# A change to a kernel

A Trainium2 kernel in raw Bass. Each change is traced through the code before it is run; then its result is given, and at the end why.

## The inputs

From the reference program:

~~~python
D_MODEL = 1024
BATCH = 1
SEQ = 512
DEPTH = 2
GRID_W = 64
Q_BLOCK = 128
N_BRANCHES = 4
BRANCH_WIDTH = 256
A_Q_HEADS = 4
A_KV_HEADS = 2
A_HEAD_DIM = 64
ROPE_THETA = 10000.0
SSM_HEADS = 4
SSM_HEAD_DIM = 64
SSM_GROUPS = 2
SSM_STATE = 128
SSM_CONV = 5
SSM_CHUNK = 128
DIFF_HEADS = 4
DIFF_QK_DIM = 32
DIFF_V_DIM = 64
REL_BUCKETS = 32
REL_MAX_DIST = 128
SGU_GROUPS = 4
SGU_GROUP_DIM = 64
SGU_CHUNK = 128
N_EXPERTS = 16
EC_CAPACITY = 2
D_FF_EXPERT = 1024
PLE_DIM = 256
EPS = 1e-6
IN_SIZES = (
    A_Q_HEADS * A_HEAD_DIM, A_KV_HEADS * A_HEAD_DIM, A_KV_HEADS * A_HEAD_DIM,
    SSM_HEADS * SSM_HEAD_DIM, SSM_HEADS * SSM_HEAD_DIM,
    SSM_GROUPS * SSM_STATE, SSM_GROUPS * SSM_STATE, SSM_HEADS, SSM_HEADS,
    DIFF_HEADS * 2 * DIFF_QK_DIM, DIFF_HEADS * 2 * DIFF_QK_DIM, DIFF_HEADS * DIFF_V_DIM,
    2 * SGU_GROUPS * SGU_GROUP_DIM,
)
IN_WIDTH = sum(IN_SIZES)
CONV_CH = SSM_HEADS * SSM_HEAD_DIM + 2 * SSM_GROUPS * SSM_STATE
N_MIXERS = 2
def setup_inputs(seed=0):
    out = dict(first_inputs(seed))
    for name, value in second_inputs(seed + 1).items():
        if name != "x":
            out[name + "_2"] = value
    return out
def setup_inputs(seed=0):
    import zlib
    import numpy as np
    out = dict(_drawn_inputs(seed))
    spreads = {}
    factors = {'g_qnorm': 6.839, 'g_knorm': 6.635, 'd_skip': 2.954, 'g_ple': 3.607, 'ffn_conv_b_2': 2.77}
    for name, (base, spread) in spreads.items():
        noise = np.random.default_rng([zlib.crc32(name.encode()), seed]).standard_normal(out[name].shape)
        drawn = base * np.exp(spread * noise) if base else spread * noise
        out[name] = __import__('jax').numpy.asarray(drawn.astype(out[name].dtype))
    for name, factor in factors.items():
        out[name] = (out[name] * factor).astype(out[name].dtype)
    return out
~~~

## The kernel

This version passes the check below. Parts that the changes do not touch are left out, as marked.

~~~python
import math
from contextlib import ExitStack, contextmanager
import concourse.bass as bass
import numpy as np
from concourse import mybir
F32 = mybir.dt.float32
F32R = mybir.dt.float32r
ALU = mybir.AluOpType
ACT = mybir.ActivationFunctionType
AXX = mybir.AxisListType.X
P = 128
S = 512
D = 1024
TB = S // P
KT = D // P
# ... lines 16 to 18 left out
REL_W = 1024
# ... lines 20 to 36 left out
class Signal:
    def __init__(self, nc, ctx, name):
        self.sem = ctx.enter_context(nc.semaphore(name))
        self.base = 0
        self.made = 0
    def inc(self):
        self.made += 1
        return self.sem, 1
# ... lines 45 to 47 left out
    def ge(self, n):
        return self.sem, self.base + n
    def own(self):
        return self.sem, self.made
class Order:
    def __init__(self, eng, done):
        self.eng, self.done = eng, done
# ... lines 55 to 57 left out
class Signals:
    def __init__(self, nc, ctx):
        self.nc, self.ctx, self.all, self.free = nc, ctx, {}, []
# ... lines 61 to 80 left out
class Tile:
    def __init__(self, srcs, groups, needs=None, pre_act=None, pre_dve=None):
        self.srcs, self.groups, self.needs, self.pre_act, self.pre_dve = srcs, groups, needs, pre_act, pre_dve
        self.elems = elements(srcs)
class Group:
    def __init__(self, steps, n, act=None, dve=None):
        self.steps, self.n, self.act, self.dve, self.needs = steps, n, act, dve, None
class Ring:
    def __init__(self, v, ctx, size, raw_slots, at=None):
        nc, sig = v.nc, v.sig
        def sb(name, i, dt):
            if at is None:
                return ctx.enter_context(nc.sbuf_tensor(v.name(f"{name}{i}"), [P, size], dt))
            n = {"w_raw": 0, "w_hi": raw_slots, "w_lo": raw_slots + 2}[name] + i
            return nc.alloc_sbuf_tensor_at(v.name(f"{name}{i}"), [P, size], dt, offset=at + n * size * 4)
        self.RAW = raw_slots
        self.raw = [sb("w_raw", i, F32) for i in range(raw_slots)]
        self.w_hi, self.w_lo = [sb("w_hi", i, F32R) for i in range(2)], [sb("w_lo", i, F32R) for i in range(2)]
        self.loaded = [sig(f"w_loaded{i}") for i in range(raw_slots)]
        self.hi_made, self.lo_made = sig("w_hi_made"), sig("w_lo_made")
        self.hi_start, self.lo_start = self.hi_made.made, self.lo_made.made
        self.tiles, self.due, self.elems, self.summed = 0, {}, {}, {}
        self.highs = self.rests = 0
    def hi_ready(self, n):
        return self.hi_made.sem, self.hi_start + n + 1
    def lo_ready(self, n):
        return self.lo_made.sem, self.lo_start + n + 1
    def load(self, sp, n, srcs):
# ... lines 109 to 113 left out
        for at, src in srcs:
            k, c = src.shape[1:]
            sp.dma_start(self.raw[n % self.RAW][:, at:at + k * c].rearrange("p (k c) -> p k c", k=k), src).then_inc(*s.dma())
        self.due[n], self.elems[n] = s.made, elements(srcs)
    def high(self, act, n):
# ... lines 119 to 121 left out
        act.wait_ge(self.loaded[n % self.RAW].sem, self.due[n])
        if n >= 2:
            act.wait_ge(*self.summed[n - 2])
        e = self.elems[n]
        act.activation(self.w_hi[n % 2][:, 0:e], self.raw[n % self.RAW][:, 0:e], ACT.Copy).then_inc(*self.hi_made.inc())
    def rest(self, dve, n):
        if n < self.rests:
            return
        self.rests = n + 1
        dve.wait_ge(*self.hi_ready(n))
        e = self.elems[n]
# ... lines 133 to 139 stand in the diff
        self.n0 = self.ring.tiles
        self.ring.tiles += len(tiles)
        self.first, self.flat = [], []
        for t in tiles:
            self.first.append(len(self.flat))
            self.flat += t.groups
        self.first.append(len(self.flat))
        summed = sig("group_summed")
        for n in range(len(tiles)):
            self.ring.summed[self.n0 + n] = summed.sem, summed.base + self.first[n + 1]
# ... lines 150 to 156 stand in the diff
        self.act_n, self.dve_n = [], []
        a = d = 0
        for g in self.flat:
            a += g.act is not None
            d += g.dve is not None
# ... lines 162 to 172 left out
    def first_high(self, act):
        self.ring.high(act, self.n0)
    def first_rest(self, dve):
        self.ring.rest(dve, self.n0)
    def run(self, pool=None, after_load=None, side=None, lead=None, tail=None, following=()):
        v, tiles, first, flat, ring, n0 = self.v, self.tiles, self.first, self.flat, self.ring, self.n0
# ... lines 179 to 184 stand in the diff
                of_w = isinstance(st[0], int)
                if of_w:
                    st = hi[:, st[0]:st[0] + st[1]], lo[:, st[0]:st[0] + st[1]]
                if isinstance(mv[0], int):
                    mv = hi[:, mv[0]:mv[0] + mv[1]], lo[:, mv[0]:mv[0] + mv[1]]
                yield st, mv, of_w
        with nc.Block() as block:
# ... lines 192 to 208 left out
            def _(act):
# ... lines 210 to 213 left out
                for n, t in enumerate(tiles):
# ... lines 215 to 220 left out
                    for i, g in enumerate(t.groups):
                        if g.act:
                            act.wait_ge(*summed.ge(first[n] + i + 1))
                            g.act(act, self.bank[first[n] + i]).then_inc(*act_took.inc())
# ... lines 225 to 231 left out
            def _(dve):
# ... lines 233 to 235 left out
                ring.rest(dve, n0)
                for n, t in enumerate(tiles):
                    if lead and n == lead.tile:
                        lead.dve_main(dve)
                    late = n == count - 1 and len(t.groups) > 4
                    if (n + 1 < count or following) and not late:
# ... lines 242 to 247 stand in the diff
                            dve.wait_ge(*summed.ge(k + 1))
                            if act_n[k]:
                                dve.wait_ge(*act_took.ge(act_n[k]))
# ... lines 251 to 256 stand in the diff
                            ring.rest(dve, n0 + n + 1)
            def bank_free(pe, k):
                b = self.before[k]
                if b is not None:
                    if act_n[b]:
# ... lines 262 to 269 stand in the diff
                last = []
                for kt in range(KT):
                    pe.wait_ge(*lead.hi_done.ge(kt + 1))
                    for out, steps in groups:
# ... lines 274 to 279 stand in the diff
                        st, mv, of_w = steps[kt]
                        ins = pe.matmul(out, st[not of_w], mv[of_w], start=False, stop=(kt == KT - 1))
                        if kt == KT - 1:
                            last.append(ins)
                for i, ins in enumerate(last):
                    ins.then_inc(*summed.inc())
            @block.tensor
            def _(pe):
                if lead:
                    lead.pe_start(pe)
                for n, t in enumerate(tiles):
                    if lead and n == lead.tile:
                        lead.pe_before_tile(pe)
# ... lines 293 to 300 stand in the diff
                            if tail:
                                tail.tail_pe(pe, k)
                        continue
                    for i, g in enumerate(t.groups):
                        k = first[n] + i
                        bank_free(pe, k)
# ... lines 307 to 315 left out
                        last.then_inc(*summed.inc())
                        if side:
                            side.pe(pe, k)
                        if lead and n < lead.tile:
                            lead.pe_during(pe, i)
                        if tail:
# ... lines 322 to 328 stand in the diff
        self.v, self.gains, self.sq, self.bank = v, gains, sq, v.ps[7]
        self.squares, self.gathered, self.summed, self.rms, self.rstd, self.rows, self.scaled, self.hi_done, self.lo_done = (
            sig(n) for n in Norm.SIGNALS)
        self.squares_before, self.gathered_before = self.squares.made, self.gathered.made
        self.kt_of = {}
        if dense:
            took = v.sig("dve_took")
            self.kt_of = {k: kt for kt, k in enumerate(groups)}
            self.adds = [(took.sem, took.base + dense.dve_n[k]) for k in groups]
    SIGNALS = ("x_squares", "squares_gathered", "squares_summed", "rms_ready", "rstd_ready", "rstd_rows", "h_scaled", "norm_hi", "norm_lo")
    def added(self, kt):
        return self.adds[kt]
    def squared(self, n):
        return self.squares.sem, self.squares_before + n
    def gathered_to(self, n):
        return self.gathered.sem, self.gathered_before + n
    def square(self, act, kt):
        act.wait_ge(*self.added(kt))
        act.activation(self.sq[:, kt, :], self.v.x[:, kt, :], ACT.Square).then_inc(*self.squares.inc())
    def gather_squares(self, eng):
        for kt in range(1, 6):
# ... lines 350 to 352 left out
            eng.tensor_tensor(self.sq[:, 0, :], self.sq[:, 0, :], self.sq[:, kt, :], ALU.add).then_inc(*self.gathered.inc())
    def sums(self, pe):
        pe.wait_ge(*self.gathered_to(5))
        for n, kt in enumerate((0, 6, 7)):
            if n:
                pe.wait_ge(*self.squared(kt + 1))
            for tb in range(TB):
                last = pe.matmul(self.bank[:, tb:tb + 1], self.sq[:, kt, tb * P:(tb + 1) * P], self.v.ones[:, 0:1], start=(n == 0 and tb == 0), stop=(n == 2 and tb == TB - 1))
        last.then_inc(*self.summed.inc())
    def root_table(self, act):
        act.activation(self.v.unused[:], self.v.ones[:, 0:TB], ACT.Sqrt)
    def root(self, act):
        act.wait_ge(*self.summed.ge(1))
        act.activation(self.v.rms[:], self.bank[:, 0:TB], ACT.Sqrt, scale=1.0 / D, bias=self.v.eps[:, 0:1]).then_inc(*self.rms.inc())
    def reciprocal(self, dve):
        dve.wait_ge(*self.rms.ge(1))
        dve.reciprocal(self.v.rstd[:], self.v.rms[:]).then_inc(*self.rstd.inc())
    def spread_to(self, pe, bank, per_token):
        for tb in range(TB):
            last = pe.matmul(bank[:, tb * P:(tb + 1) * P], per_token[:, tb:tb + 1].to_broadcast([P, P]), self.v.ident[:], start=True, stop=True)
        last.then_inc(*self.rows.inc())
    def spread(self, pe):
        pe.wait_ge(*self.rstd.ge(1))
        self.spread_to(pe, self.bank, self.v.rstd)
    def scale(self, dve):
        v = self.v
        dve.wait_ge(*self.rows.ge(1))
        for kt in range(KT):
            dve.scalar_tensor_tensor(out=v.h_plain[:, kt, :], in0=v.x[:, kt, :], scalar=self.gains[:, kt:kt + 1], in1=self.bank[:],
                                     op0=ALU.mult, op1=ALU.mult).then_inc(*self.scaled.inc())
    def low(self, dve):
        v = self.v
        for kt in range(KT):
            dve.wait_ge(*self.hi_done.ge(kt + 1))
            dve.tensor_tensor(v.h_lo[:, kt, :], v.h_plain[:, kt, :], v.h_hi[:, kt, :].bitcast(F32), ALU.subtract).then_inc(*self.lo_done.inc())
    def tail_act(self, act, k):
        kt = self.kt_of.get(k)
        if kt is not None and kt < KT - 1:
            self.square(act, kt)
        elif kt == KT - 1:
# ... lines 393 to 398 stand in the diff
        pass
    def pe_start(self, pe):
        pass
    def act_start(self, act):
        self.square(act, KT - 1)
        self.root(act)
    def dve_start(self, dve):
        self.reciprocal(dve)
    def pe_before_tile(self, pe):
        self.sums(pe)
        self.spread(pe)
    def act_main(self, act):
        v = self.v
        for kt in range(KT):
            act.wait_ge(*self.scaled.ge(kt + 1))
            act.activation(v.h_hi[:, kt, :], v.h_plain[:, kt, :], ACT.Copy).then_inc(*self.hi_done.inc())
# ... lines 415 to 420 stand in the diff
        self.gained = v.sig("router_gained")
    def gain_router(self, dve):
        v = self.v
        dve.tensor_tensor(v.w_router[:], v.w_router[:], self.gains.unsqueeze(2).to_broadcast([P, KT, 16]), ALU.mult).then_inc(*self.gained.inc())
# ... lines 425 to 430 left out
    def tail_pe(self, pe, k):
        kt = self.kt_of.get(k)
        if kt == 1:
            pe.wait_ge(*self.gained.ge(1))
        if kt:
            pe.wait_ge(*self.added(kt - 1))
            self.logits(pe, kt - 1)
    def gather_squares(self, eng):
        for kt in range(1, 7):
# ... lines 440 to 442 left out
            eng.tensor_tensor(self.sq[:, 0, :], self.sq[:, 0, :], self.sq[:, kt, :], ALU.add).then_inc(*self.gathered.inc())
    def sums(self, pe):
        for n, kt in enumerate((0, 7)):
            pe.wait_ge(*(self.squared(kt + 1) if n else self.gathered_to(6)))
            for tb in range(TB):
                last = pe.matmul(self.bank[:, tb:tb + 1], self.sq[:, kt, tb * P:(tb + 1) * P], self.v.ones[:, 0:1], start=(n == 0 and tb == 0), stop=(n == 1 and tb == TB - 1))
        last.then_inc(*self.summed.inc())
class StartNorm(Norm):
    def added(self, kt):
        return self.loaded[kt // 2]
    def gather_squares(self, dve):
        for kt in range(1, KT):
# ... lines 455 to 458 left out
    def sums(self, pe):
        pe.wait_ge(*self.gathered_to(KT - 1))
        for tb in range(TB):
            last = pe.matmul(self.bank[:, tb:tb + 1], self.sq[:, 0, tb * P:(tb + 1) * P], self.v.ones[:, 0:1], start=(tb == 0), stop=(tb == TB - 1))
        last.then_inc(*self.summed.inc())
    def act_start(self, act):
        pass
    def dve_start(self, dve):
        pass
    def pe_before_tile(self, pe):
        self.spread_to(pe, self.bank, self.v.rstd)
    def act_main(self, act):
        v = self.v
        super().act_main(act)
        for i in range(2):
            act.activation(v.rel_wide[:, i * S:(i + 1) * S], v.ps[3 + i][:], ACT.Copy).then_inc(*v.sig("rel_copied").inc())
class DoubleNorm(Norm):
    def __init__(self, v, turn, gains, sq, dense, groups):
        super().__init__(v, turn, gains, sq, dense, groups)
        self.second_sum, self.x_gained, self.pair_order = v.sig("second_sum"), v.sig("x_gained"), v.sig("double_norm_order")
# ... lines 479 to 485 left out
        kt = self.kt_of.get(k)
# ... lines 487 to 492 left out
    def act_start(self, act):
        v = self.v
        self.square(act, KT - 1)
        act.wait_ge(*self.summed.ge(1))
        act.activation(v.rms[:], self.sum_of(0), ACT.Sqrt, scale=1.0 / D, bias=v.eps[:, 0:1]).then_inc(*self.rms.inc())
        act.wait_ge(*self.second_sum.ge(1))
        act.activation(v.rms2[:], v.rstd2[:], ACT.Sqrt, scale=1.0 / D, bias=v.eps[:, 0:1]).then_inc(*self.rms.inc())
    def dve_start(self, dve):
        v = self.v
        order = Order(dve, self.pair_order)
        dve.wait_ge(*self.rms.ge(1))
        order(dve.reciprocal(v.rstd[:], v.rms[:]))
        order(dve.tensor_tensor(v.rstd2[:], v.rstd[:], v.rstd[:], ALU.mult))
        dve.tensor_tensor(v.rstd2[:], v.rstd2[:], self.sum_of(1), ALU.mult).then_inc(*self.second_sum.inc())
        dve.wait_ge(*self.rms.ge(2))
        order(dve.reciprocal(v.rstd2[:], v.rms2[:]))
        dve.tensor_tensor(v.rstd2[:], v.rstd2[:], v.rstd[:], ALU.mult).then_inc(*self.rstd.inc())
    def pe_before_tile(self, pe):
        self.part(pe, KT - 1).then_inc(*self.summed.inc())
        pe.wait_ge(*self.rstd.ge(1))
        self.spread_to(pe, self.bank, self.v.rstd2)
        self.spread_to(pe, self.v.ps[6], self.v.rstd)
# ... lines 515 to 517 left out
        for kt in kts:
# ... lines 519 to 521 left out
    nc, sig = v.nc, v.sig
# ... lines 523 to 544 left out
def h_slices(v, kt, c0=0, n=S):
# ... lines 546 to 558 left out
def out_tiles(v, w, a_hi, a_lo, kts=KT, needs=None):
    tiles = []
    for c in range(D // 256):
        groups = [Group([((kt * 256 + b * P, P), (a_hi[:, kt, :], a_lo[:, kt, :])) for kt in range(kts)], S, None, add_to_x(v, 2 * c + b)) for b in range(2)]
        tiles.append(Tile([(0, w_rows(w, c * 256, 256, kt=kts))], groups, needs=needs if c == 0 else None))
    return tiles
def k_part_tile(v, w, g, halves, needs):
    groups = [Group([((b * D + kt * P, P), halves[b]) for b in range(2)], S, None, add_to_x(v, kt)) for kt in range(KT)]
    return Tile([(0, w_rows(w, 0, D, k0=g * 256, kt=2))], groups, needs=needs)
class SmallValues:
    def __init__(self, v, layer):
        self.v, self.layer = v, slice(layer, layer + 1)
        self.cols_loaded, self.prods, self.exps = v.sig("cols_loaded"), v.sig("lambda_sums"), v.sig("lambda_exps")
# ... lines 572 to 579 left out
        tiles[2].pre_dve, tiles[3].pre_act, tiles[4].pre_dve = self.dve_sums, self.act, self.dve_lambda
# ... lines 581 to 597 left out
        at = COLS["conv_w"][0]
# ... lines 599 to 605 left out
def start_stage(v, norm, x_loaded):
    nc, sig = v.nc, v.sig
    W, K = REL_W, 1024
    v.rel_scratch = nc.dram_tensor("rel_scratch", [4, P * W], F32, kind="Internal").ap()
    def place(name, shape, at):
        return nc.alloc_sbuf_tensor_at(name, shape, F32, offset=v.layer_base + at)
    v.rel_wide, onehot, table = place("rel_wide", [P, W], 84 * K), place("bucket_onehot", [32, W], 64 * K), place("rel_table", [32, P], 68 * K)
    tables, loaded, early, made = sig("rel_tables_loaded"), sig("constants_loaded"), sig("norm_constants_loaded"), sig("rel_made")
    gain_squares = sig("gain_squares")
    with nc.Block() as block:
        @block.sync
        def _(sp):
            for i in range(4):
                sp.dma_start(v.x[:, 2 * i:2 * i + 2, :], v.io["x_t"].rearrange("(k p) t -> p k t", p=P)[:, 2 * i:2 * i + 2, :]).then_inc(*x_loaded[i].dma())
            first, second = mixer_first(v)
# ... lines 621 to 656 left out
class MixerWork:
# ... lines 658 to 663 left out
    def __init__(self, v):
        nc, sig = v.nc, v.sig
        K = 1024
        def place(name, shape, at, dt=F32):
            return nc.alloc_sbuf_tensor_at(v.name(name), shape, dt, offset=v.layer_base + at)
        self.v, self.sig = v, sig
# ... lines 670 to 699 left out
        self.sq = [place("squares0", [P, S], 6 * K), place("squares1", [P, S], z_at), place("squares2", [P, S], z_at + 2 * K)]
        self.pair_sq = [self.sq[0], self.kf]
        self.x_tok, self.b_tok = place("x_tok", [P, TB, 256], e_at), place("b_tok", [P, TB, 256], e_at + 4 * K)
        at = e_at + 8 * K
# ... lines 704 to 706 left out
        self.steps = [place(f"decay_steps{i}", [P, TB, P], at + 12 * K + 2 * K * i) for i in range(2)]
# ... lines 708 to 761 left out
        for j, at in enumerate(self.SSM):
# ... lines 763 to 765 left out
        for j, at in enumerate(self.SSM):
# ... lines 767 to 814 left out
        for k, at in enumerate(self.CONV):
# ... lines 816 to 822 left out
        for j, at in enumerate(self.SSM):
# ... lines 824 to 840 left out
        for u, (at, norm, _, _, _) in enumerate(self.DIFF):
            if at == slot:
                self.diff_maxima(dve, u)
        for u, (at, norm, _, _, _) in enumerate(self.DIFF):
            if norm == slot:
                self.diff_normalise(dve, u)
        for u, (at, norm, _, _, out) in enumerate(self.GQA):
# ... lines 848 to 872 left out
        for j, at in enumerate(self.SSM):
            if slot == at + 6:
                self.ssm_off(dve, j)
        for j, at in enumerate(self.SSM):
# ... lines 877 to 880 left out
        for j, at in enumerate(self.SSM):
# ... lines 882 to 888 left out
        sig = self.sig
# ... lines 890 to 909 left out
        summed, logs, rstd = (self.sig(name + s) for s in ("_summed", "_logs", "_rstd"))
# ... lines 911 to 1235 left out
        at = 4 * d + 2 * g
# ... lines 1237 to 1369 left out
def mixer(v, lead, turn):
    nc, sig, layer = v.nc, v.sig, v.layer
# ... lines 1372 to 1395 left out
    tiles = [features(CU, [gelu_to(m.uv[:, b, :]) for b in range(2)]), features(CV, [gelu_to(m.uv[:, 2 + b, :]) for b in range(2)]),
             features(CDQ, [scaled_query(b) for b in range(2)]), features(CDK, [copy_to(m.dk[:, b, :]) for b in range(2)]),
             Tile([(0, w_rows(w_in, CDV, 256))], [tokens_out(v, tb, 256, 256, copy_to(m.dval[:, tb, :])) for tb in range(TB)]),
             features(CQ, [copy_to(m.q[:, b, :]) for b in range(2)]),
             Tile([(0, w_rows(w_in, CKV, 256))], [features_out(v, 0, 256, copy_to(m.kf[:]))] + [
                 Group([(h_slices(v, kt, tb * P, P), (kt * 256 + P, P)) for kt in range(KT)], P, copy_to(m.val[:, tb, :])) for tb in range(TB)])]
# ... lines 1402 to 1404 left out
    tiles.append(features(CZ, [(z_tanh(b), z_gate(b)) for b in range(2)]))
# ... lines 1406 to 1450 left out
        first = n - (len(tiles) - 3)
# ... lines 1452 to 1459 left out
    dense = Dense(v, None, tiles, banks=v.ps[0:2], ring=v.ring)
    m.dense = dense
    tiles[-4].needs = sig("dve_took").ge(gate_adds)
    for t, n in ((12, 3), (20, 2), (28, 0), (36, 1)):
        tiles[t].groups[1].needs = {3: sig("sgu_lo"), 2: sig("diff_lo"), 0: sig("gqa_taken"), 1: sig("y_lo")}[n].ge(2)
    after = RouterNorm(v, turn, v.gain("g_moe"), v.h_plain, dense, range(len(dense.flat) - KT, len(dense.flat)))
    tiles[6].pre_dve = after.gain_router
    dense.run(after_load=side_loads, side=m, pool=m.pool, lead=lead, tail=after)
    return loads, after
def expert_ring(v):
    nc = v.nc
    size = 4 * D * 4
    K = 1024
# ... lines 1473 to 1475 left out
class ExpertLoads:
    NT, RING, EARLY = 12, 9, 4
    def __init__(self, v):
        self.v, self.ring = v, expert_ring(v)
        self.landed, self.first_landed = v.expert_landed, v.expert_first_landed
        self.first_tile = None
# ... lines 1482 to 1495 left out
def moe(v, loads, norm, small):
    nc, sig = v.nc, v.sig
# ... lines 1498 to 1501 left out
    ctx = ExitStack()
# ... lines 1503 to 1506 left out
    with ctx:
        def sb(name, shape, dt=F32):
            return ctx.enter_context(nc.sbuf_tensor(v.name(name), shape, dt))
# ... lines 1510 to 1546 left out
        with nc.Block() as block:
# ... lines 1548 to 1601 left out
            def vector_pair(dve, i):
# ... lines 1603 to 1606 left out
                for h in range(2):
                    dve.wait_ge(*at(g_act, i, h + 1))
                    dve.wait_ge(*(at(front, i, 2) if h == 0 else at(used, i, 8)))
                    rows = in_blocks(act_sb[:, h, :])
# ... lines 1611 to 1658 left out
            def tensor_router(pe):
                def turn(n):
# ... lines 1661 to 1793 left out
        small.added = lambda kt: at(sc_taken, NP - 1, kt + 1)
# ... lines 1795 to 1797 left out
class PleStart(Norm):
    tile = 1
    def __init__(self, v, turn):
        super().__init__(v, turn, v.gain("g_ple"), v.h_plain)
        nc, K = v.nc, 1024
        def place(name, shape, at, dt=F32):
            return nc.alloc_sbuf_tensor_at(v.name(name), shape, dt, offset=v.layer_base + at * K)
        self.p_t, self.p_hi, self.p_lo = place("p_t", [P, 2, S], 4), place("p_hi", [P, 2, S], 8, F32R), place("p_lo", [P, 2, S], 12, F32R)
        self.loaded, self.p_high = v.sig("p_loaded"), v.sig("p_hi_made")
        w_ple = v.io["w_ple"][v.layer, :, :].rearrange("a k n -> (a k) n")
        self.first = [[(0, w_rows(w_ple, 0, D, kt=2))]]
    def added(self, kt):
        raise NotImplementedError
# ... lines 1811 to 1831 left out
    def pe_before_tile(self, pe):
        pass
    def act_start(self, act):
        for kt in range(KT):
            self.square(act, kt)
        self.root_table(act)
# ... lines 1838 to 1840 left out
    def dve_start(self, dve):
        self.add(dve)
# ... lines 1843 to 1854 left out
def ple(v, lead, turn, following, next_norm):
    nc, sig, layer = v.nc, v.sig, v.layer
    def place(name, shape, at):
        return nc.alloc_sbuf_tensor_at(v.name(name), shape, F32, offset=v.layer_base + at * 1024)
    products, sq = place("p_products", [P, KT, S], 16), place("ple_squares", [P, KT, S], 50)
# ... lines 1860 to 1867 left out
    tiles = [Tile(lead.first[0], [Group([((kc * D + kt * P, P), (lead.p_hi[:, kc, :], lead.p_lo[:, kc, :])) for kc in range(2)], S, copy_to(products[:, kt, :]))
                                  for kt in range(KT)])]
# ... lines 1870 to 1872 left out
    dense = Dense(v, None, tiles, banks=v.ps[0:7], ring=v.ring)
    after = next_norm(sq, dense, range(KT, 2 * KT))
    loads = late_values(v)
    if v.next_small:
        v.next_small.wire(tiles)
        loads = v.next_small.load_at
    dense.run(lead=lead, tail=after, following=following, after_load=loads)
# ... lines 1880 to 1886 stand in the diff
    c = v.col2
    w_up, w_down = v.io["ffn_w_up_2"][layer], v.io["ffn_w_down_2"][layer]
    with ExitStack() as ctx:
        def sb(name, dt=F32):
            return ctx.enter_context(nc.sbuf_tensor(v.name(name), [P, S], dt))
# ... lines 1892 to 1896 left out
        steps = FB // 2
# ... lines 1898 to 1907 left out
        for s in range(steps):
# ... lines 1909 to 1925 left out
            def pre_act(act, s=s, i=i):
# ... lines 1927 to 1929 left out
                for b in range(2):
                    act.activation(y_hi[i][b][:], vacc[i][b][:], ACT.Copy).then_inc(*hi_done.inc())
            def pre_dve(dve, s=s, i=i):
                for b in range(2):
                    dve.wait_ge(*hi_done.ge(2 * s + b + 1))
                    dve.tensor_tensor(y_lo[i][b][:], vacc[i][b][:], y_hi[i][b][:].bitcast(F32), ALU.subtract).then_inc(*lo_done.inc())
            downs.append(k_part_tile(v, w_down, s, [(y_hi[i][b][:], y_lo[i][b][:]) for b in range(2)], (lo_done.sem, lo_done.base + 2 * s + 2)))
# ... lines 1937 to 1953 left out
            group += 8 if kind == "d" else 2
        tiles = [{"g": gates, "v": vals, "d": downs}[kind][s] for kind, s in order]
        for n, (kind, s) in enumerate(order):
# ... lines 1957 to 1963 stand in the diff
    def __init__(self, v, ctx, dense_done):
        nc, sig = v.nc, v.sig
        def sb(name, shape, dt=F32):
            return ctx.enter_context(nc.sbuf_tensor(v.name(name), shape, dt))
# ... lines 1968 to 1972 left out
        self.rows = [self.all_rows[:, 4 * i:4 * i + 4, :] for i in two]
# ... lines 1974 to 2053 left out
    def turn(self, pe, u):
# ... lines 2055 to 2061 left out
    def copies(self, act, u):
# ... lines 2063 to 2065 left out
        for j in range(2):
            act.wait_ge(*self.probs_turned.ge(2 * u + j + 1))
            act.activation(self.turned[u % 2][j][:, 0:nk, :], self.t_ps[j][:, 0:nk * P].rearrange("p (k q) -> p k q", q=P), ACT.Copy).then_inc(*self.copied.inc())
# ... lines 2069 to 2081 left out
    def take_high(self, act, u):
        act.wait_ge(*self.pv_done.ge(u + 1))
        act.activation(self.o_hi[:, u // 4, :], self.o_ps[:], ACT.Copy).then_inc(*self.hi_taken.inc())
    def take_low(self, dve, u):
        n = u // 4
        dve.wait_ge(*self.hi_taken.ge(n + 1))
# ... lines 2088 to 2094 stand in the diff
    c = v.col2
    scratch = nc.dram_tensor("forget_scratch", [H, S], F32, kind="Internal").ap()
    with ExitStack() as ctx:
        tiles = []
        a = ForgettingAttention(v, ctx, lambda n: dense.act_done(n))
        t = [ctx.enter_context(nc.sbuf_tensor(v.name(f"f_tmp{i}"), [H, S], F32)) for i in range(3)]
# ... lines 2101 to 2117 left out
        def forget_sums(dve):
            dve.wait_ge(*dense.act_done(1))
# ... lines 2120 to 2140 left out
        def gain(kts, more=None):
            def rows(dve):
# ... lines 2143 to 2146 left out
        tiles[1].pre_act, tiles[1].pre_dve = constants_r, gain(range(0, 4))
        tiles[2].pre_act, tiles[2].pre_dve = forget_logs, gain(range(4, 8), forget_sums)
        tiles[3].needs, tiles[4].needs = lead.x_gained.ge(8), constants.ge(2)
        for g in range(4):
            tiles.append(k_part_tile(v, w_out, g, [(a.o_hi[:, 2 * g + b, :], a.o_lo[:, 2 * g + b, :]) for b in range(2)], a.lo_taken.ge(2 * g + 2)))
        def forget_rows(sp, n):
# ... lines 2153 to 2157 left out
            if n >= 4 and (n - 4) % 3 == 0 and g < 4:
                if g >= 2:
                    sp.wait_ge(*a.maxed.ge(16 * (g - 1)))
                for i in range(4):
# ... lines 2162 to 2168 stand in the diff
    C, NCH = 64, 8
    def __init__(self, v, ctx, dense_done):
        nc, sig = v.nc, v.sig
        def sb(name, shape, dt=F32):
            return ctx.enter_context(nc.sbuf_tensor(v.name(name), shape, dt))
# ... lines 2174 to 2194 left out
    def steps(self, slot):
# ... lines 2196 to 2252 left out
    def sums(self, dve, g):
        for i in range(2):
            h = 2 * g + i
            b = self.b_sum[:, i, :]
            dve.wait_ge(*self.log_ok.ge(h + 1))
            self.order(dve, dve.tensor_tensor_scan(b, self.v.chunk_mask[:], b, 0.0, ALU.mult, ALU.add))
            bv = b.rearrange("p (n c) -> p n c", c=self.C)
            if g >= 1:
                dve.wait_ge(*self.kt_ok.ge(h - 1))
            dve.tensor_tensor(self.eend[i][:].rearrange("p (n c) -> p n c", c=self.C), bv[:, :, self.C - 1:self.C].to_broadcast([P, self.NCH, self.C]),
                              bv, ALU.subtract).then_inc(*self.b_ok.inc())
            self.order(dve, dve.tensor_scalar(self.f[:, i, :], self.f[:, i, :], -1.0, 1.0, ALU.mult, ALU.add))
# ... lines 2265 to 2273 left out
    def operands(self, dve, g):
        for i in range(2):
            h = 2 * g + i
            dve.wait_ge(*self.e_ok.ge(3 * h + 3))
            self.order(dve, dve.tensor_copy(self.decay[:, i, :], self.eb[i][:].rearrange("p (n c) -> p n c", c=self.C)[:, :, self.C - 1]))
            dve.tensor_tensor(self.enb[i][:], self.enb[i][:], self.f[:, i, :], ALU.mult)
            dve.tensor_tensor(self.eend[i][:], self.eend[i][:], self.f[:, i, :], ALU.mult)
            dve.scalar_tensor_tensor(out=self.eb[i][:], in0=self.eb[i][:], scalar=0.5, in1=self.q[:, i, :], op0=ALU.mult, op1=ALU.mult).then_inc(*self.ops_ok.inc())
# ... lines 2282 to 2349 left out
    def take_out(self, act, h):
# ... lines 2351 to 2355 left out
        act.activation(self.o[:, i, :], self.o_ps[:], ACT.Copy).then_inc(*self.oc_ok.inc())
# ... lines 2357 to 2359 left out
    def roots(self, act, g):
        for h in (2 * g, 2 * g + 1):
            act.wait_ge(*self.sum_ok.ge(h + 1))
            act.activation(self.rs[h % 2][:], (self.kt_ps, self.a_ps)[h % 2][:], ACT.Ln, scale=1.0 / P, bias=self.v.eps[:, 0:1]).then_inc(*self.ln_ok.inc())
        for h in (2 * g, 2 * g + 1):
            act.wait_ge(*self.ln_ok.ge(h + 1))
            act.activation(self.rs[h % 2][:], self.rs[h % 2][:], ACT.Exp, scale=-0.5).then_inc(*self.rstd_ok.inc())
    def scale(self, dve, h):
# ... lines 2368 to 2371 left out
        dve.tensor_tensor(o, o, self.gate[g % 2][:, i, :], ALU.mult).then_inc(*self.scaled.inc())
    def take_high(self, act, h):
        act.wait_ge(*self.scaled.ge(h + 1))
        act.activation(self.o_hi[:, h, :], self.o[:, h % 2, :], ACT.Copy).then_inc(*self.hi_taken.inc())
    def take_low(self, dve, h):
        dve.wait_ge(*self.hi_taken.ge(h + 1))
# ... lines 2378 to 2384 stand in the diff
    with ExitStack() as ctx:
        r = GatedRecurrence(v, ctx, lambda n: dense.dve_done(n) if n % 4 != 2 else dense.act_done(n))
        lb = r.lb
# ... lines 2388 to 2392 left out
        def bounds_dve(dve):
            v.order(dve.tensor_tensor(lb[:, 2, :], c("lb0"), c("lb1"), ALU.max))
            v.order(dve.tensor_tensor(lb[:, 0, :], c("lb0"), lb[:, 2, :], ALU.subtract))
            dve.tensor_tensor(lb[:, 1, :], c("lb1"), lb[:, 2, :], ALU.subtract).then_inc(*lbs.inc())
# ... lines 2397 to 2419 left out
        tiles = []
        for g in range(4):
            done = r.ops_ok.ge(2 * g) if g >= 1 else None
            gated = r.scaled.ge(2 * g - 2) if g >= 2 else None
            tiles.append(Tile([(0, w_rows(w, g * 256, 256))], [features_out(v, i * P, 256, tanh_to(r.q, g, i, done), times_one_more(r.q, i)) for i in range(2)]))
            tiles.append(Tile([(0, w_rows(w, D + g * 256, 256))], [features_out(v, i * P, 256, tanh_to(r.f, g, i, done), forget(2 * g + i)) for i in range(2)]))
            tiles.append(Tile([(0, w_rows(w, 2 * D + g * 256, 256))], [tokens_out(v, tb, 256, 256, inputs_to(g, tb)) for tb in range(TB)]))
            tiles.append(Tile([(0, w_rows(w, 3 * D + g * 256, 256))], [
                features_out(v, i * P, 256, tanh_to(r.gate[g % 2], g, i, gated), times_one_more(r.gate[g % 2], i)) for i in range(2)]))
# ... lines 2429 to 2436 stand in the diff
    v = Env()
    v.nc, v.io, v.out = nc, io, out
    names = {}
    def name(n):
        names[n] = names.get(n, 0) + 1
        return f"{n}_{names[n]}"
    v.name = name
    ctx = ExitStack()
    with ctx:
        v.sig = Signals(nc, ctx)
        def sb(n, shape, dt=F32):
            return ctx.enter_context(nc.sbuf_tensor(n, shape, dt))
        v.ps = [ctx.enter_context(nc.psum_tensor(f"bank{i}", [P, S], F32)) for i in range(8)]
# ... lines 2450 to 2455 left out
        v.h_plain = nc.alloc_sbuf_tensor_at("h_plain", [P, KT, S], F32, offset=v.h_base + 16 * D)
        v.ring_base = aligned(nc.sbuf_base)
        v.ring = Ring(v, ctx, 8 * 256, 2)
# ... lines 2459 to 2462 left out
        v.gains, v.ones_gain, v.gain_pair = sb("gains", [P, 88]), sb("ones_gain_squares", [P, KT, 2]), sb("gain_pair", [P, KT])
# ... lines 2464 to 2469 left out
        for turn in range(2):
# ... lines 2471 to 2476 left out
        first = ExitStack()
        with first:
            def sb1(n, shape):
                return first.enter_context(nc.sbuf_tensor(n, shape, F32))
# ... lines 2481 to 2492 left out
            for layer in range(DEPTH):
                v.layer = slice(layer, layer + 1)
                if layer == 0:
                    v.small_values = SmallValues(v, 0)
                    with v.sig.part():
                        x_loaded = [v.sig(f"x_loaded{i}") for i in range(4)]
                        lead = StartNorm(v, 0, v.gain("g_mix"), v.h_plain)
                        lead.loaded = [(s.sem, s.made + 16) for s in x_loaded]
# ... lines 2501 to 2504 left out
                with v.sig.part():
# ... lines 2506 to 2509 left out
                    if last:
                        lead = ple(v, lead, 0, fox_first(v), lambda sq, dense, groups: DoubleNorm(v, 0, v.gain_pair, sq, dense, groups))
                    else:
                        now, v.layer = v.layer, slice(layer + 1, layer + 2)
                        following, next_gain, v.layer = mixer_first(v), v.gain("g_mix"), now
                        lead = ple(v, lead, 1, following, lambda sq, dense, groups: Norm(v, 1, next_gain, sq, dense, groups))
        assert late_base == aligned(nc.sbuf_base)
# ... lines 2517 to 2526 stand in the diff
    t = np.arange(S)
    f32 = np.float32
# ... lines 2529 to 2569 left out
        at, wd = COLS[n]
# ... lines 2571 to 2591 left out
        at, wd = COLS2[n]
# ... lines 2593 to 2613 left out
~~~

## The check

Each version is built for the chip and then run in the instruction-level simulator with its race detector on. The run must end, and the outputs must be finite and agree with the reference within bounds. A version can fail by a data race, a semaphore race, a deadlock, NaN or inf, wrong values, a read of memory that it has not written, or a refusal by the build. The simulator fills memory that was never written with NaN and refuses most reads of bytes that still belong to an earlier tile.

## Change 1, to the kernel above

~~~diff
--- before.py
+++ after.py
@@ -133,7 +133,7 @@
         dve.tensor_tensor(self.w_lo[n % 2][:, 0:e], self.raw[n % self.RAW][:, 0:e], self.w_hi[n % 2][:, 0:e].bitcast(F32),
                           ALU.subtract).then_inc(*self.lo_made.inc())
 class Dense:
-    def __init__(self, v, ctx, tiles, raw_slots=3, banks=None, at=None, ring=None):
+    def __init__(self, v, ctx, tiles, raw_slots=3, banks=None, at=None, ring=None, first_banks=()):
         self.v, self.tiles = v, tiles
         sig = v.sig
         self.ring = ring or Ring(v, ctx, max(t.elems for t in tiles), raw_slots, at)
@@ -150,7 +150,7 @@
         banks = banks or v.ps
         self.bank, self.before, last_in = [], [], {}
         for k in range(len(self.flat)):
-            bank = banks[k % len(banks)]
+            bank = first_banks[k] if k < len(first_banks) else banks[(k - len(first_banks)) % len(banks)]
             self.bank.append(bank)
             self.before.append(last_in.get(id(bank)))
             last_in[id(bank)] = k
@@ -179,6 +179,9 @@
         act_n, dve_n, count = self.act_n, self.dve_n, len(self.tiles)
         nc, sig = v.nc, v.sig
         summed, act_took, dve_took = sig("group_summed"), sig("act_took"), sig("dve_took")
+        raw = lead is not None and lead.raw
+        if raw:
+            lead.follow(self)
         def operands(n, g):
             hi, lo = ring.w_hi[(n0 + n) % 2], ring.w_lo[(n0 + n) % 2]
             for st, mv in g.steps:
@@ -242,6 +245,8 @@
                         ring.rest(dve, n0 + n + 1)
                     if t.pre_dve:
                         t.pre_dve(dve)
+                    if raw and n == lead.tile:
+                        ring.rest(dve, n0 + n + 2)
                     for i, g in enumerate(t.groups):
                         if g.dve:
                             k = first[n] + i
@@ -251,6 +256,8 @@
                             g.dve(dve, self.bank[k]).then_inc(*dve_took.inc())
                         if side:
                             side.dve(dve, first[n] + i)
+                        if tail:
+                            tail.tail_dve(dve, first[n] + i)
                         if lead and n < lead.tile:
                             lead.dve_during(dve, i)
                         if late and following and i == 1:
@@ -262,8 +269,28 @@
                         pe.wait_ge(*act_took.ge(act_n[b]))
                     if dve_n[b]:
                         pe.wait_ge(*dve_took.ge(dve_n[b]))
-            def first_tile_by_rows(pe):
+            def raw_tile_by_rows(pe):
                 n = lead.tile
+                groups = [(self.bank[first[n] + i][:, 0:g.n], list(operands(n, g))) for i, g in enumerate(tiles[n].groups)]
+                for i in range(len(groups)):
+                    bank_free(pe, first[n] + i)
+                for kt in range(KT):
+                    pe.wait_ge(*lead.raw_high_to(kt + 1))
+                    for out, steps in groups:
+                        w_hi, w_lo = steps[kt][0]
+                        pe.matmul(out, w_hi, lead.raw_hi[:, kt, :], start=(kt == 0), stop=False)
+                        pe.matmul(out, w_lo, lead.raw_hi[:, kt, :], start=False, stop=False)
+                    if kt == 1:
+                        lead.sums(pe)
+                    if kt == 3:
+                        lead.spread(pe)
+                for kt in range(KT):
+                    pe.wait_ge(*lead.raw_rest_to(kt + 1))
+                    for out, steps in groups:
+                        last = pe.matmul(out, steps[kt][0][0], lead.raw_lo[:, kt, :], start=False, stop=(kt == KT - 1))
+                        if kt == KT - 1:
+                            last.then_inc(*lead.raw_summed.inc())
+            def first_tile_by_rows(pe, n):
                 groups = [(self.bank[first[n] + i][:, 0:g.n], list(operands(n, g))) for i, g in enumerate(tiles[n].groups)]
                 for i in range(len(groups)):
                     bank_free(pe, first[n] + i)
@@ -274,6 +301,8 @@
                         st, mv, of_w = steps[kt]
                         pe.matmul(out, st[0], mv[0], start=(kt == 0), stop=False)
                         pe.matmul(out, st[of_w], mv[not of_w], start=False, stop=False)
+                if raw:
+                    pe.wait_ge(*summed.ge(first[n]))
                 for kt in range(KT):
                     pe.wait_ge(*lead.lo_done.ge(kt + 1))
                     for out, steps in groups:
@@ -293,8 +322,11 @@
                     pe.wait_ge(*ring.lo_ready(n0 + n))
                     if t.needs:
                         pe.wait_ge(*t.needs)
-                    if lead and n == lead.tile:
-                        first_tile_by_rows(pe)
+                    if lead and n in ((lead.tile, lead.tile + 1) if raw else (lead.tile,)):
+                        if raw and n == lead.tile:
+                            raw_tile_by_rows(pe)
+                        else:
+                            first_tile_by_rows(pe, n)
                         for k in range(first[n], first[n + 1]):
                             if side:
                                 side.pe(pe, k)
@@ -322,7 +354,7 @@
                             tail.tail_pe(pe, k)
         sig.stage_end()
 class Norm:
-    tile = 0
+    tile, raw = 0, False
     def __init__(self, v, turn, gains, sq, dense=None, groups=None):
         def sig(name):
             return v.sig(f"{name}{turn}")
@@ -393,6 +425,8 @@
             self.root_table(act)
     def tail_pe(self, pe, k):
         pass
+    def tail_dve(self, dve, k):
+        pass
     def tail_pool(self, pool):
         self.gather_squares(pool)
     def pool_start(self, pool):
@@ -415,6 +449,71 @@
     def dve_main(self, dve):
         self.scale(dve)
         self.low(dve)
+class RawNorm(Norm):
+    raw = True
+    def __init__(self, v, turn, gains, sq, dense, groups, at, rows_at):
+        super().__init__(v, turn, gains, sq, dense, groups)
+        self.raw_hi, self.raw_lo = (v.nc.alloc_sbuf_tensor_at(v.name(n), [P, KT, S], F32R, offset=at + 16 * 1024 * i) for i, n in enumerate(("raw_hi", "raw_lo")))
+        self.rows_kept = v.nc.alloc_sbuf_tensor_at(v.name("rstd_rows_kept"), [P, S], F32, offset=rows_at)
+        self.raw_high_done, self.raw_rest_done, self.raw_summed, self.rows_copied = (v.sig(n) for n in RawNorm.RAW_SIGNALS)
+        self.raw_before = self.raw_high_done.made, self.raw_rest_done.made
+    RAW_SIGNALS = ("raw_high", "raw_rest", "raw_summed", "rstd_rows_copied")
+    def follow(self, dense):
+        self.ring, self.next, self.raw_groups = dense.ring, dense.n0 + 1, [dense.bank[k][:, 0:g.n] for k, g in enumerate(dense.tiles[0].groups)]
+    def raw_high_to(self, n):
+        return self.raw_high_done.sem, self.raw_before[0] + n
+    def raw_rest_to(self, n):
+        return self.raw_rest_done.sem, self.raw_before[1] + n
+    def raw_high(self, act, kt):
+        act.wait_ge(*self.added(kt))
+        act.activation(self.raw_hi[:, kt, :], self.v.x[:, kt, :], ACT.Copy, scale=self.gains[:, kt:kt + 1]).then_inc(*self.raw_high_done.inc())
+    def raw_rest(self, dve, kt):
+        dve.wait_ge(*self.raw_high_to(kt + 1))
+        dve.scalar_tensor_tensor(out=self.raw_lo[:, kt, :], in0=self.v.x[:, kt, :], scalar=self.gains[:, kt:kt + 1], in1=self.raw_hi[:, kt, :].bitcast(F32),
+                                 op0=ALU.mult, op1=ALU.subtract).then_inc(*self.raw_rest_done.inc())
+    def tail_act(self, act, k):
+        kt = self.kt_of.get(k)
+        if kt is not None and kt < KT - 1:
+            self.square(act, kt)
+            self.raw_high(act, kt)
+        elif kt == KT - 1:
+            self.root_table(act)
+    def tail_dve(self, dve, k):
+        kt = self.kt_of.get(k)
+        if kt is not None and 4 <= kt < KT - 1:
+            self.raw_rest(dve, kt - 4)
+    def act_start(self, act):
+        self.square(act, KT - 1)
+        self.raw_high(act, KT - 1)
+        self.root(act)
+    def dve_start(self, dve):
+        for kt in range(3, KT - 1):
+            self.raw_rest(dve, kt)
+        self.reciprocal(dve)
+        self.raw_rest(dve, KT - 1)
+    def pe_before_tile(self, pe):
+        pass
+    def act_main(self, act):
+        act.wait_ge(*self.rows.ge(1))
+        act.activation(self.rows_kept[:], self.bank[:], ACT.Copy).then_inc(*self.rows_copied.inc())
+        super().act_main(act)
+    def scale_row(self, dve, kt):
+        v = self.v
+        dve.scalar_tensor_tensor(out=v.h_plain[:, kt, :], in0=v.x[:, kt, :], scalar=self.gains[:, kt:kt + 1], in1=self.bank[:],
+                                 op0=ALU.mult, op1=ALU.mult).then_inc(*self.scaled.inc())
+    def dve_main(self, dve):
+        dve.wait_ge(*self.rows.ge(1))
+        for kt in range(KT):
+            if kt == 2:
+                self.ring.rest(dve, self.next)
+            self.scale_row(dve, kt)
+        self.scale_sums(dve)
+        self.low(dve)
+    def scale_sums(self, dve):
+        dve.wait_ge(*self.rows_copied.ge(1))
+        for i, out in enumerate(self.raw_groups):
+            dve.wait_ge(*self.raw_summed.ge(i + 1))
+            dve.tensor_tensor(out, out, self.rows_kept[:], ALU.mult).then_inc(*self.v.sig("group_summed").inc())
 class RouterNorm(Norm):
     def __init__(self, v, turn, gains, sq, dense, groups):
         super().__init__(v, turn, gains, sq, dense, groups)
@@ -1880,7 +1979,7 @@
     return after
 def ffn_first(v, layer):
     return [[(0, w_rows(v.io["ffn_w_up_2"][layer], at, 256))] for at in (0, 22 * P)]
-def ffn(v, layer, lead, following, next_gain, turn):
+def ffn(v, layer, lead, following, next_norm):
     nc, sig = v.nc, v.sig
     FB = 22
     F = FB * P
@@ -1957,7 +2056,7 @@
             if kind == "d":
                 tiles[n - 1].pre_act, tiles[n - 1].pre_dve = hooks[s]
         dense = Dense(v, None, tiles, banks=v.ps[0:7], ring=v.ring)
-        after = Norm(v, turn, next_gain, v.h_plain, dense, range(len(dense.flat) - KT, len(dense.flat)))
+        after = next_norm(v.h_plain, dense, range(len(dense.flat) - KT, len(dense.flat)))
         dense.run(lead=lead, tail=after, following=following)
         return after
 class ForgettingAttention:
@@ -2088,7 +2187,7 @@
         dve.tensor_tensor(self.o_lo[:, n, :], self.o_ps[:], self.o_hi[:, n, :].bitcast(F32), ALU.subtract).then_inc(*self.lo_taken.inc())
 def fox_first(v):
     return [[(0, w_rows(v.io["att_w_in_2"][0], D, 256))], [(0, w_rows(v.io["w_forget"], 0, P))]]
-def fox(v, lead, following, next_gain, turn):
+def fox(v, lead, following, next_norm):
     nc, sig = v.nc, v.sig
     w, w_out = v.io["att_w_in_2"][0], v.io["att_w_out_2"][0]
     H = 16
@@ -2162,7 +2261,7 @@
                     h = 4 * g + i
                     sp.dma_start(a.rows[g % 2][:, i, :], scratch[h:h + 1, :].to_broadcast([P, S])).then_inc(*a.rows_in.dma())
         dense = Dense(v, None, tiles, banks=v.ps[0:3], ring=v.ring)
-        after = Norm(v, turn, next_gain, v.h_plain, dense, range(len(dense.flat) - KT, len(dense.flat)))
+        after = next_norm(v.h_plain, dense, range(len(dense.flat) - KT, len(dense.flat)))
         dense.run(after_load=forget_rows, side=a, lead=lead, tail=after, following=following)
         return after
 class GatedRecurrence:
@@ -2378,7 +2477,7 @@
         dve.tensor_tensor(self.o_lo[:, h, :], self.o[:, h % 2, :], self.o_hi[:, h, :].bitcast(F32), ALU.subtract).then_inc(*self.lo_taken.inc())
 def hgrn_first(v):
     return [[(0, w_rows(v.io["hgrn_w_in_2"][0], at, 256))] for at in (0, D)]
-def hgrn(v, lead, following, next_gain, turn):
+def hgrn(v, lead, following, next_norm):
     nc, sig = v.nc, v.sig
     w, w_out = v.io["hgrn_w_in_2"][0], v.io["hgrn_w_out_2"][0]
     c = v.col2
@@ -2429,8 +2528,8 @@
         for g in range(4):
             tiles.append(k_part_tile(v, w_out, g, [(r.o_hi[:, 2 * g + b, :], r.o_lo[:, 2 * g + b, :]) for b in range(2)], r.lo_taken.ge(2 * g + 2)))
         tiles[0].pre_act, tiles[0].pre_dve = bounds_act, bounds_dve
-        dense = Dense(v, None, tiles, banks=v.ps[0:3], ring=v.ring)
-        after = Norm(v, turn, next_gain, v.h_plain, dense, range(len(dense.flat) - KT, len(dense.flat)))
+        dense = Dense(v, None, tiles, banks=v.ps[0:3], ring=v.ring, first_banks=v.ps[5:7])
+        after = next_norm(v.h_plain, dense, range(len(dense.flat) - KT, len(dense.flat)))
         dense.run(side=r, lead=lead, tail=after, following=following)
         return after
 def program(nc, io, out):
@@ -2517,10 +2616,14 @@
         sb("late_values", [P, aligned(sum(late)) + 64])
         v.col2 = lambda n: v.cols2[:, COLS2[n][0]:COLS2[n][0] + COLS2[n][1]]
         col2 = v.col2
-        lead = fox(v, lead, ffn_first(v, 0), col2("g_ffn")[:, 0:8], 1)
-        lead = ffn(v, 0, lead, hgrn_first(v), col2("g_hgrn"), 0)
-        lead = hgrn(v, lead, ffn_first(v, 1), col2("g_ffn")[:, 8:16], 1)
-        lead = ffn(v, 1, lead, (), v.gains[:, 56:64], 0)
+        late_top = nc.sbuf_base
+        K = 1024
+        def raw_norm(turn, gains, at, rows_at):
+            return lambda sq, dense, groups: RawNorm(v, turn, gains, sq, dense, groups, late_top + at, late_top + rows_at)
+        lead = fox(v, lead, ffn_first(v, 0), raw_norm(1, col2("g_ffn")[:, 0:8], 0, 32 * K))
+        lead = ffn(v, 0, lead, hgrn_first(v), raw_norm(0, col2("g_hgrn"), 32 * K, 12 * K))
+        lead = hgrn(v, lead, ffn_first(v, 1), raw_norm(1, col2("g_ffn")[:, 8:16], 0, 32 * K))
+        lead = ffn(v, 1, lead, (), lambda sq, dense, groups: Norm(v, 0, v.gains[:, 56:64], sq, dense, groups))
         last_norm(v, lead)
 def shape_constants():
     i = np.arange(P)
~~~

### Trace

1. The diff in order.
- `Dense.__init__` gains `first_banks`; the first groups may take other PSUM banks.
- `run` computes `raw` and calls `lead.follow(self)`.
- DVE gets an early `ring.rest(dve, n0 + n + 2)` and `tail.tail_dve`.
- PE gets `raw_tile_by_rows`; `first_tile_by_rows` takes `n` and waits for `summed.ge(first[n])`; the dispatch covers tiles 0 and 1.
- `Norm` gets `raw = False` and an empty `tail_dve`.
- `RawNorm` is new: `raw_hi` and `raw_lo` (16 KiB each), `rows_kept` (2 KiB), and four signals.
- `ffn`, `fox` and `hgrn` take `next_norm`; `hgrn` passes `first_banks=v.ps[5:7]`.
- `program` places the raw buffers at `late_top` plus 0 or 32 KiB, and the rows at plus 32 or 12 KiB.

2. Bank choice in `hgrn`. Groups 0 and 1 take banks 5 and 6. Group 2 has index (2-2)%3, so bank 0; group 3 takes bank 1, group 4 bank 2, group 5 bank 0. `before` is None for groups 0 to 4 and is 2 for group 5. With an empty `first_banks` the expression is the old `k % len(banks)`. Do banks 5 and 6 clash with the recurrence? Its operands need `q`, which comes from these same groups through `tanh_to` and `times_one_more`, so its matmuls on that data follow the takes. The bank assignment inside the class is left out.

3. Who increments `group_summed`? Tile 0 no longer increments it on PE. Each last matmul there increments `raw_summed`, and DVE waits for 1 and then 2 before multiplying and incrementing `group_summed` to base+1 and base+2. Could PE increment for tile 1 first, so that different increments meet one wait? PE executes `pe.wait_ge(*summed.ge(first[n]))` with first[1]=2 before the low pass that carries tile 1's increments. The order is fixed: DVE 1, DVE 2, PE 3, PE 4.

4. PE trips of tile 0. At kt=0 it waits for `raw_high` 1 and issues `w_hi` with start=True, then `w_lo`, for both groups, each in its own bank. At kt=1 it runs `sums` into bank 7: gathered 5, then squares 7 and 8. At kt=3 `spread` waits for `rstd`. At kt=7 it needs `raw_high` 8. The low pass ends with stop and `raw_summed`. Starts clear only their own banks, and bank 7 is separate from 0, 1, 5 and 6. The three products `w_hi*raw_hi`, `w_lo*raw_hi` and `w_hi*raw_lo` match the old split, and scaling by rstd afterwards is linear per token column.

5. Does this wait in a circle? ACT `act_start` issues square 7, raw_high 7, then `root`, which needs `sums`. `sums` needs squares 7 and 8 and raw_high 2, all earlier on ACT or on Pool. DVE issues raw_rest 3 to 6, the reciprocal, and raw_rest 7. Rests 3 to 6 need only tail highs 4 to 7; the reciprocal needs `root`. PE's spread then proceeds. In the tail, `tail_dve` at kt=4 needs raw high 1, which needs add 1 only. No cycle.

6. DVE main: scale rows 0 and 1, `ring.rest(n0+1)`, rows 2 to 7, `scale_sums`, `low`. ACT main: copy bank 7, then eight `h_hi` copies waiting for `scaled` 1 to 8. Row 2 waits on `high(n0+1)`. If ACT issued that after `act_main` it would hang; the deciding lines, 215 to 220, are left out. PE's tile 1 high pass needs `hi_done` 1 to 8, available without PE. Its low pass needs two scaled sums, which need only raw sums and `rows_copied`.

7. The early `rest(n0+2)`. It writes `w_lo[n0%2]`, which tile 0 reads. It waits for `high(n0+2)`, which waits for `group_summed` 2, behind both `raw_summed` increments. PE matmuls complete in order, so every tile 0 read is over. ACT reaches this high after its two tile 0 takes, which need no DVE group work in the printed queue. Later calls return through `if n < self.rests`.

8. Operand legality. `scale_sums` has one PSUM input and one SBUF input with a 4-byte PSUM output, hence `rows_kept`. `scale=self.gains[:, kt:kt + 1]` is a `[P,1]` pointer, which ACTIVATE takes. `raw_rest` reads only SBUF. Both splits compute x times gain in fp32, so the residue is consistent.

9. Bank 7 readers. ACT's copy and DVE's `scale_row` both wait only for `rows.ge(1)`. Are they ordered? No printed line orders them. The Trainium skill's PSUM page says a ScalarE read beside a VectorE read of one bank and quadrant collides on the chip. Neither writes bank 7, so the bytes cannot change through ordering; it is a failure only if the check counts read against read. `scale_sums` does wait for `rows_copied`.

10. Placement. Tail writes to `raw_hi` at `late_top` meet fox storage while its last tile reads `o_hi` and `o_lo`. The rows buffer, whose work ends earlier, is 16 KiB; the allocation order is left out. In `ffn` the raw area ends at 32 KiB and the rows follow at 32 to 34; its own tail uses 32 to 64 KiB, consistent with a stage held under 32 KiB. In `hgrn` the rows at 12 KiB are last read by the second scaling, while group 0's take may already write `r.q`; whether those bytes meet is in unprinted lines. `h_plain` as the squares buffer is overwritten only after `rows`, hence after `sums`.

11. Old norm values. `lead.raw` exists on every lead derived from `Norm`, and `DoubleNorm` and `PleStart` keep False. The final `ffn` passes a plain `Norm` as tail.

12. Weighing. Semaphore counts, ring reuse and arithmetic close. The open risks are the unordered ACT and DVE reads of bank 7, first if read pairs are counted, then overlays and ACT's order in unprinted lines. The riskiest new access whose closing lines are printed is DVE's in-place scaling of tile 0's sums, closed by `raw_summed.ge(i + 1)`, `rows_copied.ge(1)` and PE's wait for `summed.ge(first[n])`. The forecast is a narrow pass, with a race the nearest alternative.

Verdict before the run: it passes the check (chance of passing: 60 in 100).

### Result

The version failed with a data race.

~~~text
PsumBankConflict: PSUM bank conflict (core 0): Activation READ(bank7) and the earlier DVE READ(bank7) both use PSUM bank 7, partitions 0-31, and nothing orders them: the earlier instruction is DVE instruction #1672 and engine Activation is only synchronized with DVE instructions through #1662.
Prior Instruction I-18397 : DVE TensorScalarPtr out=[dt.float32@h_plain_49_set+3584:[[4096, 128], [1, 512]]] in=[dt.float32@x_set+3584:[[4096, 128], [1, 512]], dt.float32@cols_second_50_set+40:[[401, 128], [1, 1]], dt.float32@bank7_set:[[512, 128], [1, 512]]] op0=AluOpType.mult reverse0=False op1=AluOpType.mult reverse1=False apply_transpose=False is_tensor_scalar_addr=False is_scalar_tensor_tensor=True is_tensor_tensor_scan=False negate_second_output=False  update:S[h_scaled1]++1
Current Instruction I-18057 : ACT Activation wait:S[rstd_rows1]>=3 out=[dt.float32@rstd_rows_kept_1_15072_set:[[512, 128], [1, 512]]] in=[dt.float32@bank7_set:[[512, 128], [1, 512]], 0, 1, 0] func=ActivationFunctionType.Copy  update:S[decay_rows]++1
~~~

## Trying a fix

Step 9 found it: the Activation is ACT's `rows_kept` copy of bank 7, and DVE #1672 is row 7 of `scale_row` (x offset 3584 = 7 × 512). `dve_main` must wait for `rows_copied` before row 0; the wait in `scale_sums` comes after all eight rows.

~~~diff
--- before.py
+++ after.py
@@ -504,4 +504,5 @@
     def dve_main(self, dve):
         dve.wait_ge(*self.rows.ge(1))
+        dve.wait_ge(*self.rows_copied.ge(1))
         for kt in range(KT):
             if kt == 2:
~~~

ACT's copy needs only `rows`, which PE's `spread` gives after DVE's earlier reciprocal, so the added wait closes no circle, and all eight scalings then follow the copy. No count and no byte of storage changes. The message comes from the first raw stage, whose gains are those of `ffn`; faults in later stages may still be hidden, above all the overlay of `rows_kept` at 12 KiB in `hgrn`. A pass is favoured. Chance of passing: 76 in 100.

The patched version failed with a data race.

~~~text
RaceCondition: Single-core race (core 0)
READ(x) without proper synchronization with prior op WRITE(x) which is DVE instruction #1926, but this READ is only synchronized with DVE instructions through #1923.
Prior Instruction I-19054 : DVE TensorTensor wait:S[act_took]>=229 out=[dt.float32@x_set:[[4096, 128], [1, 512]]] in=[dt.float32@x_set:[[4096, 128], [1, 512]], dt.float32@bank5_set:[[512, 128], [1, 512]]] op=AluOpType.add  update:S[dve_took]++1
[cut]
~~~

### A second try, on top of the first

The first fault is gone and one it hid shows. The printed write is the `add_to_x` of row 0 from bank 5 (x offset 0); the reader is cut. Norms alternate turns because a tail norm is built in `ffn` before its lead has finished. `RAW_SIGNALS` carry no turn. When the `hgrn` norm is built, its lead has made 7 `raw_high` and 3 `raw_rest`, so `raw_before` holds those counts, not the final 8 and 8. The lead's eighth high then satisfies `raw_high_to(1)` for the new norm, and `raw_rest(0)`, likely the cut reader, reads row 0 without waiting for its own high, whose `added(0)` wait orders the addition. The change's untagged names set it off. `raw_high` and `raw_rest` need the turn; `raw_summed` and `rows_copied` count within one stage.

~~~diff
--- before.py
+++ after.py
@@ -456,7 +456,7 @@
         self.raw_hi, self.raw_lo = (v.nc.alloc_sbuf_tensor_at(v.name(n), [P, KT, S], F32R, offset=at + 16 * 1024 * i) for i, n in enumerate(("raw_hi", "raw_lo")))
         self.rows_kept = v.nc.alloc_sbuf_tensor_at(v.name("rstd_rows_kept"), [P, S], F32, offset=rows_at)
-        self.raw_high_done, self.raw_rest_done, self.raw_summed, self.rows_copied = (v.sig(n) for n in RawNorm.RAW_SIGNALS)
+        names = f"raw_high{turn}", f"raw_rest{turn}", "raw_summed", "rstd_rows_copied"
+        self.raw_high_done, self.raw_rest_done, self.raw_summed, self.rows_copied = (v.sig(n) for n in names)
         self.raw_before = self.raw_high_done.made, self.raw_rest_done.made
-    RAW_SIGNALS = ("raw_high", "raw_rest", "raw_summed", "rstd_rows_copied")
     def follow(self, dense):
         self.ring, self.next, self.raw_groups = dense.ring, dense.n0 + 1, [dense.bank[k][:, 0:g.n] for k, g in enumerate(dense.tiles[0].groups)]
~~~

With turns 1, 0 and 1, every pair of lead and tail counts apart, and the third norm starts after the first one's eight increments. Each `raw_rest` then waits for its own `raw_high`, which waits for the addition. Two more semaphores are needed, out of the 256 on the core, of which some are reserved, and the pool's state is left out. The overlays of `hgrn`, at 12 KiB for the rows and at 0 for its tail, may still hide a fault. A pass is likelier. Chance of passing: 77 in 100.

The patched version passed the check.

The run confirms the two cures together: DVE's `scale_row` reads follow the ACT copy, and each turn counts its own `raw_high` and `raw_rest`. The name hunk was not run alone, and the patched version was not run on a chip. The older `rows_copied.ge(1)` in `scale_sums` is now redundant. That `raw_rest(0)` was the reader remains likely, not shown.

## Why change 1 failed

The first fault is decided by the Trainium skill's PSUM page: two engines on one bank and quadrant must be ordered, reads included. It measured ScalarE beside VectorE reads raising `PSUM_COLLISION`, mostly with wrong data. Before, DVE alone read the spread rows.

The second rule: a wait for at least a count passes on any increments that reach it, so its base must include every increment that can land before those it means to count. `Norm` had the turn in its names.

The trace in hindsight. Step 9 found the exact pair, then discounted it: "the bytes cannot change through ordering; it is a failure only if the check counts read against read". The first half looks only at stored bytes. The PSUM page that the step cites says colliding reads mostly return wrong data. Step 12 then ranked this fault as open and still forecast a narrow pass.

Step 7 states that ACT reaches the early high after its two tile 0 takes; the printed lines do not settle that order.

Step 5 says that `tail_dve` at kt=4 "needs raw high 1, which needs add 1 only", and step 12 that the semaphore counts close. Both hold for the norm that `fox` builds and fail for the norms that `ffn` and `hgrn` build: neither step recounted `raw_before` while the lead still owed increments. Step 4 misses the same: in the stages that those two norms lead, PE's wait at kt=7 is met by the norm's own seventh `raw_high`, not its eighth. Printed lines were enough: `Norm` names its signals with `turn`, and `RAW_SIGNALS` does not. The body of `Signals` is left out, but uses such as `self.v.sig("group_summed")` show that one name gives one signal.

To carry over. When a change lets a second engine read a PSUM bank, look for a semaphore that orders it against every other engine's access to that bank and quadrant. Two engines' reads of one bank and quadrant that the same wait releases, with nothing else to order them, are already a fault. When two live objects share a counter, recount each base at the moment it is taken, with the increments that the older object still owes.
